# A change to a kernel

A Trainium2 kernel in Tile. Each change is traced through the code before it is run; then its result is given, and at the end why.

## The inputs

From the reference program:

~~~python
D_MODEL = 1024
BATCH = 1
SEQ = 512
DEPTH = 1
S5_WIDTH = 512
S5_GROUP = 16
S5_GROUPS = S5_WIDTH // S5_GROUP
S5_STATE = 64
S5_DT_MIN = 1e-3
S5_DT_MAX = 1e-1
DA_HEADS = 4
DA_HEAD_DIM = 64
DA_V_DIM = 2 * DA_HEAD_DIM
DA_QK_WIDTH = DA_HEADS * 2 * DA_HEAD_DIM
DA_V_WIDTH = DA_HEADS * DA_V_DIM
DA_SUBLN_EPS = 1e-5
Q_BLOCK = 128
RW_HEAD = 64
RW_WIDTH = 512
RW_HEADS = RW_WIDTH // RW_HEAD
RW_DECAY_LORA = 32
RW_A_LORA = 32
RW_V_LORA = 32
RW_G_LORA = 96
RW_LN_EPS = 64e-5
RW_SHIFT_WIDTH = 3 * RW_WIDTH + RW_DECAY_LORA + RW_A_LORA + RW_G_LORA
N_BRANCH = 3
BRANCH_WIDTH = 512
IN_S5_END = S5_WIDTH
IN_Q_END = IN_S5_END + DA_QK_WIDTH
IN_K_END = IN_Q_END + DA_QK_WIDTH
IN_V_END = IN_K_END + DA_V_WIDTH
IN_RW_END = IN_V_END + RW_SHIFT_WIDTH
N_IN = IN_RW_END + N_BRANCH * D_MODEL
RW_R_END = RW_WIDTH
RW_K_END = 2 * RW_WIDTH
RW_V_END = 3 * RW_WIDTH
RW_W_END = RW_V_END + RW_DECAY_LORA
RW_A_END = RW_W_END + RW_A_LORA
NORM_EPS = 1e-6
~~~

The reference program's inputs, by name, type and shape:

~~~text
x: float32 [1, 512, 1024]
norm1_g: float32 [1, 1024]
w_in: float32 [1, 1024, 6816]
s5_lambda_re: float32 [1, 32, 64]
s5_lambda_im: float32 [1, 32, 64]
s5_log_dt: float32 [1, 32]
s5_b_re: float32 [1, 32, 64, 16]
s5_b_im: float32 [1, 32, 64, 16]
s5_c_re: float32 [1, 32, 16, 64]
s5_c_im: float32 [1, 32, 16, 64]
s5_d: float32 [1, 512]
s5_w_glu: float32 [1, 512, 512]
da_q_gain: float32 [1, 2, 64]
da_k_gain: float32 [1, 2, 64]
da_lambda: float32 [1, 4, 64]
da_subln_g: float32 [1, 128]
rw_mu: float32 [1, 1696]
rw_w0: float32 [1, 512]
rw_w2: float32 [1, 32, 512]
rw_a0: float32 [1, 512]
rw_a2: float32 [1, 32, 512]
rw_g2: float32 [1, 96, 512]
rw_k_k: float32 [1, 512]
rw_k_a: float32 [1, 512]
rw_r_k: float32 [1, 8, 64]
rw_ln_g: float32 [1, 512]
rw_ln_b: float32 [1, 512]
rw_v0: float32 [0, 512]
rw_v1: float32 [0, 512, 32]
rw_v2: float32 [0, 32, 512]
w_branch: float32 [1, 3, 512, 1024]
w_out: float32 [1, 1024, 1024]
norm2_g: float32 [1, 1024]
w_ffn_in: float32 [1, 1024, 5632]
w_ffn_out: float32 [1, 2816, 1024]
~~~

## The kernel

This version passes the check below. Parts that the changes do not touch are left out, as marked.

~~~python
import math
from contextlib import ExitStack, contextmanager
import numpy as np
import concourse.bass as bass
import concourse.tile as tile
from concourse import mybir
from concourse._compat import with_exitstack
F32 = mybir.dt.float32
F32R = mybir.dt.float32r
I32 = mybir.dt.int32
AF = mybir.ActivationFunctionType
ALU = mybir.AluOpType
AX = mybir.AxisListType
PSUM = bass.MemoryType.PSUM
P = 128
T = 512
DM = 1024
DFF = 2816
KD = DM // P
KF = DFF // P
NPAIR = 4
CH = 64
NCH = T // CH
LAM_INIT = 0.8 - 0.6 * math.exp(-0.3 * 0)
NARENA = 14
NSPLIT = (6, 4, 4)
DECAY_C = 0.5 * math.exp(-0.5)
PCOLS = {}
# ... lines 29 to 34 left out
NPCOL = _at
CONSTS = {}
# ... lines 37 to 41 left out
NCONST = _at
def const_array():
    a = np.zeros((P, NCONST), np.float32)
    def put(name, v):
        o, c = CONSTS[name]
        a[: v.shape[0], o:o + c] = v
# ... lines 48 to 57 left out
    put("neg", np.where(i[None] <= i[:, None], 0.0, -1e30))
    put("scan", np.broadcast_to((np.arange(T) % CH != 0), (P, T)).astype(np.float32))
    put("wide", np.eye(P, 240))
    return a
class Slots:
    def __init__(self, what, pieces):
        self.what, self.free, self.live = what, list(pieces), []
        self.low = len(self.free)
    def get(self):
        assert self.free, f"no free {self.what}"
        t = self.free.pop(0)
        self.low = min(self.low, len(self.free))
        return t
class Env:
    def __init__(self, ctx, tc, consts, pcols):
        self.tc, self.nc = tc, tc.nc
        nc = self.nc
        self.n = 0
        self.cpool = ctx.enter_context(tc.tile_pool(name="cpool", bufs=1))
        self.bpool = ctx.enter_context(tc.tile_pool(name="bpool", bufs=NARENA))
        self.dpool = ctx.enter_context(tc.tile_pool(name="dpool", bufs=1, space=bass.MemoryType.DRAM))
        ppool = ctx.enter_context(tc.tile_pool(name="ppool", bufs=1, space=PSUM))
        self.rings = {}
        self.pools = {}
        arenas = [self.arena(f"ar{i}", F32, (P, 4 * T)) for i in range(NARENA)]
        def cut(a):
            return [x[:, q * T:(q + 1) * T] for x in a for q in range(4)]
        nb, nr, ns = NSPLIT
        self.pools["rwbig"] = Slots("rw big", arenas[:nb])
        self.pools["rw"] = Slots("rw slot", cut(arenas[nb:nb + nr]))
        self.early = cut(arenas[nb + nr:NARENA - 3])
        self.pools["s"] = Slots("slot", self.early + cut(arenas[NARENA - 3:]))
        banks = [ppool.tile([P, 512], F32, name=f"bank{i}") for i in range(8)]
        self.pools["pd"] = Slots("dense bank", banks[0:2])
        self.pools["prw"] = Slots("rw bank", banks[2:5])
        self.pools["ps"] = Slots("bank", banks[5:8])
        self.where = {}
        self.scopes = []
        self.cur = "s"
        self.const = self.cpool.tile([P, NCONST], F32, name="const")
        nc.sync.dma_start(self.const, consts)
        self.pcol = self.cpool.tile([P, NPCOL], F32, name="pcol")
        nc.sync.dma_start(self.pcol, pcols)
        self.ident = self.c("ident")
    def arena(self, name, dt, shape):
        return self.bpool.tile(list(shape), dt, tag="b", name=self.uid(name))
    def c(self, name):
        o, c = CONSTS[name]
        return self.const[:, o:o + c]
    def pc(self, name, j=0, n=1, rows=P):
        o, c = PCOLS[name]
        return self.pcol[0:rows, o + j:o + j + n]
    def uid(self, s):
        self.n += 1
        return f"{s}_{self.n}"
    def _take(self, pool, shape, keep):
        piece = self.pools[pool].get()
        rows, dims = shape[0], list(shape[1:])
        n = int(np.prod(dims))
        v = piece[0:rows, 0:n]
        if len(dims) > 1:
            names = "abcdefg"[:len(dims)]
            v = v.rearrange(f"p ({' '.join(names)}) -> p {' '.join(names)}", **dict(zip(names, dims)))
        self.where[id(v)] = (v, pool, piece)
        if not keep:
            self.scopes[-1].append(v)
        return v
    def free(self, *tiles):
        for v in tiles:
            _, pool, piece = self.where.pop(id(v))
            self.pools[pool].free.append(piece)
    def slot(self, name, shape=(P, T), keep=False):
        return self._take(self.cur, shape, keep)
    def big(self, name, shape):
        return self._take("rwbig", shape, True)
    def shrink(self):
        assert len(self.pools["s"].free) == 16
        self.pools["s"].free = [x for x in self.pools["s"].free if not any(x is y for y in self.early)]
    def bank(self, name):
        return self._take("prw" if self.cur == "rw" else "ps", (P, 512), False)
    def dense_bank(self):
        return self._take("pd", (P, T), True)
    def scope(self, pool=None):
        @contextmanager
        def cm():
            old, self.cur = self.cur, pool or self.cur
            self.scopes.append([])
            yield
            for v in self.scopes.pop():
                if id(v) in self.where:
                    self.free(v)
            self.cur = old
        return cm()
    def small(self, name, shape, dt=F32, bufs=3, tag=None):
        tag = tag or name
        ring = self.rings.setdefault(tag, [[], 0])
        if len(ring[0]) < bufs:
            ring[0].append(self.cpool.tile(list(shape), dt, name=self.uid(tag)))
        t = ring[0][ring[1] % bufs]
        ring[1] += 1
        return t
    def dram(self, name, shape):
        return self.dpool.tile(list(shape), F32, name=self.uid(name))
    def rsqrt(self, dst, src, mulc, addc, n):
        nc = self.nc
        x = self.small("rq_x", [P, n], tag=f"rqx{n}")
        nc.vector.tensor_scalar(x, src, mulc, addc, ALU.mult, ALU.add)
        yi = self.small("rq_i", [P, n], I32, tag=f"rqi{n}")
        nc.vector.tensor_scalar(yi, x.bitcast(I32), 1, None, ALU.arith_shift_right)
        nc.vector.tensor_scalar(yi, yi, -1.0, 1597463007.0, ALU.mult, ALU.add)
        y = yi.bitcast(F32)
        nc.vector.tensor_scalar(x, x, -0.5, None, ALU.mult)
        t = self.small("rq_t", [P, n], tag=f"rqt{n}")
        for it in range(3):
            nc.vector.tensor_tensor(t, y, y, ALU.mult)
            nc.vector.tensor_tensor(t, t, x, ALU.mult)
            o = dst if it == 2 else self.small("rq_y", [P, n], tag=f"rqy{n}")
            nc.vector.scalar_tensor_tensor(o, t, 1.5, y, ALU.add, ALU.mult)
            y = o
    def split(self, src, hi, lo, scale=None):
        nc = self.nc
        if scale is None:
            nc.scalar.copy(hi, src)
            nc.vector.tensor_tensor(lo, src, hi.bitcast(F32), ALU.subtract)
        else:
            nc.scalar.activation(hi, src, AF.Copy, scale=scale)
            nc.vector.scalar_tensor_tensor(lo, src, scale, hi.bitcast(F32), ALU.mult, ALU.subtract)
    def head_ss(self, ps, sq):
        for b in range(4):
            self.nc.tensor.matmul(ps[:, b, :], sq[:, b * P:(b + 1) * P], self.c("sel"), start=True, stop=True)
    def head_bc(self, ps, v):
        w = self.slot("hbc")
        self.nc.vector.tensor_copy(w.rearrange("p (g n) -> p g n", n=64), v.unsqueeze(2).broadcast_to([P, 8, 64]))
        for b in range(4):
            self.nc.tensor.matmul(ps[:, b * P:(b + 1) * P], w[:, b * P:(b + 1) * P], self.ident, start=True, stop=True)
        self.free(w)
class Rwkv:
    def __init__(self, E, lora):
        self.E = E
        nc = E.nc
        w2, a2, g2 = lora
        self.wl = E.cpool.tile([64, 2, 512], F32, name="rw_wl")
        nc.gpsimd.memset(self.wl, 0.0)
        nc.sync.dma_start(self.wl[0:32, 0], w2)
        nc.sync.dma_start(self.wl[32:64, 1], a2)
        self.wg = E.cpool.tile([96, 512], F32, name="rw_wg")
        nc.sync.dma_start(self.wg, g2)
        pc = E.pc
        self.om = E.cpool.tile([P, 14], F32, name="rw_om")
        o = PCOLS["mu_r"][0]
        nc.vector.tensor_scalar(self.om, E.pcol[:, o:o + 14], -1.0, 1.0, ALU.mult, ALU.add)
        self.half = E.cpool.tile([P, 12], F32, name="rw_half")
        nc.vector.tensor_scalar(self.half[:, 0:8], pc("w0", 0, 8), 0.5, None, ALU.mult)
        nc.vector.tensor_scalar(self.half[:, 8:12], pc("k_a", 0, 4), 0.5, None, ALU.mult)
        self.omka = E.cpool.tile([P, 4], F32, name="rw_omka")
        nc.vector.tensor_scalar(self.omka, self.half[:, 8:12], -1.0, 1.0, ALU.mult, ALU.add)
        self.r, self.k, self.v = [None] * 4, [None] * 4, [None] * 4
    def shift(self, ps, which, j=0, rows=P):
        E, nc = self.E, self.E.nc
        z = E.slot("z", (rows, T), keep=True)
        col = PCOLS["mu_" + which][0] + j
        oc = col - PCOLS["mu_r"][0]
        nc.scalar.activation(z, ps, AF.Identity, scale=self.om[0:rows, oc:oc + 1])
        nc.vector.scalar_tensor_tensor(z[:, 1:T], ps[:, 0:T - 1], E.pcol[0:rows, col:col + 1], z[:, 1:T],
                                       ALU.mult, ALU.add)
        return z
    def take(self, ps, which, j=0):
        nc = self.E.nc
        with self.E.scope("rw"):
            if which == "b":
                z = self.shift(ps, "b", 0, 64)
                nc.scalar.activation(z[0:32], z[0:32], AF.Tanh)
                self.zb = z
            elif which == "a":
# ... lines 232 to 234 left out
                self.zg = z
            else:
                getattr(self, which)[j] = self.shift(ps, which, j)
    def prep(self, p):
        with self.E.scope("rw"):
            return self._prep(p)
    def _prep(self, p):
        E, nc = self.E, self.E.nc
        hv = self.half
        cs = slice(p * P, (p + 1) * P)
        r, k, v = self.r[p], self.k[p], self.v[p]
        psw = E.bank("psw")
# ... lines 247 to 259 left out
        W = E.small("W", [P, NCH, CH + 1], bufs=2)
        nc.gpsimd.memset(W[:, :, 0:1], 1.0)
        cum3 = cum.rearrange("p (c t) -> p c t", t=CH)
        nc.scalar.activation(W[:, :, 1:CH + 1], cum3, AF.Exp, scale=-DECAY_C)
        wc = E.small("wc", [P, NCH], bufs=5)
        nc.gpsimd.tensor_copy(wc, W[:, :, CH])
        IW = E.slot("IW")
        nc.scalar.activation(IW, cum, AF.Exp, scale=DECAY_C)
        E.free(cum)
        kkn = E.slot("kkn")
        nc.vector.tensor_scalar(kkn, k, E.pc("k_k", p), None, ALU.mult)
        sq = E.slot("sq")
        nc.scalar.activation(sq, kkn, AF.Square)
        pss = E.bank("pss")
        E.head_ss(pss[:, 0:8].rearrange("p (b h) -> p b h", h=2), sq)
        E.free(sq)
        ri = E.small("ri", [P, 8])
        E.rsqrt(ri, pss[:, 0:8], 1.0, 0.0, 8)
        E.free(pss)
        nc.vector.tensor_scalar(ri, ri, 1e12, None, ALU.min)
        psb = E.bank("psb")
        E.head_bc(psb, ri)
        nc.vector.tensor_tensor(kkn, kkn, psb, ALU.mult)
        E.free(psb)
        ar = E.big("ar", (P, NCH, 2, 2, CH))
        kk3 = kkn.rearrange("p (c t) -> p c t", t=CH)
        r3 = r.rearrange("p (c t) -> p c t", t=CH)
        for h in range(2):
            me, ot = slice(64 * h, 64 * h + 64), slice(64 - 64 * h, 128 - 64 * h)
            nc.gpsimd.memset(ar[ot, :, h], 0.0)
            nc.gpsimd.tensor_tensor(ar[me, :, h, 0, :], kk3[me], W[me, :, 0:CH], ALU.mult)
            nc.gpsimd.tensor_tensor(ar[me, :, h, 1, :], r3[me], W[me, :, 1:CH + 1], ALU.mult)
        kb = E.small("kb", [P, NCH, 2, CH], bufs=1)
        IW3 = IW.rearrange("p (c t) -> p c t", t=CH)
        bt = E.slot("bt")
        nc.vector.scalar_tensor_tensor(bt, ta, 1.0, kkn, ALU.add, ALU.mult)
        E.free(kkn)
        nc.vector.scalar_tensor_tensor(kb[:, :, 1, :], bt.rearrange("p (c t) -> p c t", t=CH), -0.5, IW3,
                                       ALU.mult, ALU.mult)
        nc.vector.tensor_scalar(ta, ta, hv[:, 8 + p:9 + p], self.omka[:, p:p + 1], ALU.mult, ALU.add)
        km = bt
        nc.vector.tensor_tensor(km, k, ta, ALU.mult)
        E.free(k, ta)
        nc.vector.tensor_tensor(kb[:, :, 0, :], km.rearrange("p (c t) -> p c t", t=CH), IW3, ALU.mult)
        E.free(IW)
        nc.vector.scalar_tensor_tensor(r, r, E.pc("r_k", p), km, ALU.mult, ALU.mult)
        E.free(km)
        pbo = E.bank("pbo")
        nc.tensor.matmul(pbo, E.c("blk"), r, start=True, stop=True)
        E.free(r)
        bo = E.slot("bo", keep=True)
        nc.vector.tensor_tensor(bo, v, pbo, ALU.mult)
        E.free(pbo)
        ku = E.big("ku", (P, 2, NCH, P))
        kbT, uv = ku[:, 0], ku[:, 1]
        nc.gpsimd.memset(uv[64:128], 0.0)
        for q in range(2):
            pt = E.bank("pt")
            for c in range(4):
                nc.tensor.transpose(pt[:, c * P:(c + 1) * P], kb[:, 4 * q + c].rearrange("p a t -> p (a t)"), E.ident)
            nc.scalar.copy(kbT[:, 4 * q:4 * q + 4].rearrange("p c n -> p (c n)"), pt)
            E.free(pt)
            pv = E.bank("pv")
            for c in range(4):
                t0 = (4 * q + c) * CH
                nc.tensor.transpose(pv[0:CH, c * P:(c + 1) * P], v[:, t0:t0 + CH], E.ident)
            nc.scalar.copy(uv[0:64, 4 * q:4 * q + 4].rearrange("p c n -> p (c n)"), pv[0:CH])
            E.free(pv)
        E.free(v)
        aam = E.big("aam", (P, NCH, 2, 2, CH))
        msk = E.c("maa").unsqueeze(1).broadcast_to([P, 4, P])
        for q in range(4):
            pa = E.bank("pa")
            for c in range(2):
                cc = 2 * q + c
                nc.tensor.matmul(pa[:, c * 256:(c + 1) * 256], kb[:, cc].rearrange("p a t -> p (a t)"),
                                 ar[:, cc].rearrange("p h a t -> p (h a t)"), start=True, stop=True)
            nc.vector.tensor_tensor(aam[:, 2 * q:2 * q + 2].rearrange("p c h a t -> p (c h) (a t)"),
                                    pa.rearrange("p (u n) -> p u n", n=P), msk, ALU.mult)
            E.free(pa)
        return dict(wc=wc, ar=ar, bo=bo, kbT=kbT, ku=ku, uv=uv, aam=aam)
    def inverse(self, o):
        with self.E.scope("rw"):
            self._inverse(o)
    def _inverse(self, o):
        E, nc = self.E, self.E.nc
        V = nc.vector
        H = 64
        D = E.slot("D", (H, 16, 16))
        dd = E.dram("dd", [H, 16, 16])
        for b in range(4):
            src = o["aam"][64 + 16 * b:80 + 16 * b].rearrange("s c h a t -> s (c h) a t")[:, :, 0, 16 * b:16 * b + 16]
            nc.sync.dma_start(dd[16 * b:16 * b + 16].rearrange("u s t -> s u t"), src)
        nc.sync.dma_start(D, dd)
        XY = E.slot("XYd", (H, 2, 16, 16))
        X = XY[:, 0]
        nc.gpsimd.memset(X, 0.0)
        nc.gpsimd.memset(X.rearrange("p t c -> p (t c)")[:, 0:256:17], 1.0)
        tmp = E.slot("Xt", (H, 16, 16))
        for s in range(15):
            nt, ncol = 15 - s, s + 1
            tv = tmp[:, 0:nt, 0:ncol]
            V.tensor_tensor(tv, D[:, s, s + 1:16].unsqueeze(2).broadcast_to([H, nt, ncol]),
                            X[:, s, 0:ncol].unsqueeze(1).broadcast_to([H, nt, ncol]), ALU.mult)
            V.tensor_tensor(X[:, s + 1:16, 0:ncol], X[:, s + 1:16, 0:ncol], tv, ALU.add)
        V.tensor_copy(XY[:, 1], X.rearrange("p t c -> p c t"))
        dxy = E.dram("dxy", [H, 2, 16, 16])
        nc.sync.dma_start(dxy, XY)
        E.free(D, XY, tmp)
        xy = [E.slot("xy", (P, 8, CH), keep=True) for _ in range(2)]
        for q in range(2):
            nc.gpsimd.memset(xy[q], 0.0)
            for b in range(4):
                us = slice(16 * b + 8 * q, 16 * b + 8 * q + 8)
                for lo, ri in ((64, 0), (0, 1)):
                    nc.sync.dma_start(xy[q][lo + 16 * b:lo + 16 * b + 16, :, 16 * b:16 * b + 16],
                                      dxy[us, ri].rearrange("u t c -> t u c"))
        o["xy"] = xy
        B, R = slice(0, 64), slice(64, 128)
        a_ab = o["aam"][R].rearrange("s c h a t -> s (c h) a t")[:, :, 0, :]
        for li in range(2):
            lm = E.c("lev")[R, 64 * li:64 * li + 64]
            for q in range(2):
                t = xy[q]
                am = E.slot("am", (P, 8, CH))
                nc.gpsimd.tensor_tensor(am[R], a_ab[:, 8 * q:8 * q + 8], lm.unsqueeze(1).broadcast_to([64, 8, CH]), ALU.mult)
                pu = E.bank("pu")
                for u in range(8):
                    nc.tensor.matmul(pu[B, u * CH:(u + 1) * CH], am[R, u], t[R, u], start=True, stop=True)
                U = am
                nc.scalar.copy(U[B].rearrange("p u t -> p (u t)"), pu[B])
                E.free(pu)
                jobs = [(B, U, t)] + ([(R, t, U)] if li == 0 else [])
                pps = []
                for rows, lt, rt in jobs:
                    pp = E.bank("pi")
                    for u in range(8):
                        nc.tensor.matmul(pp[rows, u * CH:(u + 1) * CH], lt[B, u], rt[B, u], start=True, stop=True)
                    pps.append((rows, pp))
                for rows, pp in pps:
                    v = t[rows].rearrange("p u t -> p (u t)")
                    V.tensor_tensor(v, v, pp[rows], ALU.add)
                    E.free(pp)
                E.free(am)
    def chain(self, o):
        E, nc = self.E, self.E.nc
        B, R = slice(0, 64), slice(64, 128)
        Z = None
        with E.scope("rw"):
            y = o["y"] = E.slot("y", keep=True)
        aam, ar, uv, kbT, xy, wc = (o[n] for n in ("aam", "ar", "uv", "kbT", "xy", "wc"))
        for c in range(NCH):
            with E.scope("rw"):
                pt = E.bank("pT")
                for h in range(2):
                    d = pt[B, h * CH:(h + 1) * CH]
                    nc.tensor.matmul(d, aam[:, c, h, 0], uv[:, c, h * CH:(h + 1) * CH], start=True, stop=Z is None)
                    if Z is not None:
                        nc.tensor.matmul(d, ar[:, c, h, 0], Z, start=False, stop=True)
                ts = E.small("Ts", [P, 2 * CH], bufs=2)
                nc.scalar.copy(ts[B], pt[B, 0:2 * CH])
                pu = E.bank("pU")
                for h in range(2):
                    w = slice(h * CH, (h + 1) * CH)
                    nc.tensor.matmul(pu[R, w], xy[c // 4][B, 2 * (c % 4) + h], ts[B, w], start=True, stop=True)
                nc.vector.tensor_copy(uv[R, c], pu[R, 0:P])
                E.free(pt, pu)
                if c < NCH - 1:
                    pz = E.bank("pZ")
                    for h in range(2):
                        nc.tensor.matmul(pz[h * 64:(h + 1) * 64, 0:CH], kbT[:, c, h * 64:(h + 1) * 64],
                                         uv[:, c, h * CH:(h + 1) * CH], start=True, stop=True)
                py = E.bank("pY")
                for h in range(2):
                    d = py[h * 64:(h + 1) * 64, 0:CH]
                    nc.tensor.matmul(d, uv[:, c, h * CH:(h + 1) * CH], aam[:, c, h, 1], start=True, stop=Z is None)
                    if Z is not None:
                        nc.tensor.matmul(d, Z, ar[:, c, h, 1], start=False, stop=True)
                nc.scalar.copy(y[:, c * CH:(c + 1) * CH], py[:, 0:CH])
                if c < NCH - 1:
                    Zn = E.small("Z", [P, CH], bufs=4)
                    if Z is None:
                        nc.vector.tensor_scalar(Zn, pz[:, 0:CH], wc[:, c:c + 1], None, ALU.mult)
                    else:
                        nc.vector.scalar_tensor_tensor(Zn, pz[:, 0:CH], wc[:, c:c + 1], zw, ALU.mult, ALU.add)
                    Z = Zn
                    if c < NCH - 2:
                        zw = E.small("Zw", [P, CH], bufs=4)
                        nc.gpsimd.tensor_scalar(zw, Z, wc[:, c + 1:c + 2], None, ALU.mult)
        E.free(aam, ar, o["ku"], *xy)
    def finish(self, p, o, dst):
        E, nc = self.E, self.E.nc
        cs = slice(p * P, (p + 1) * P)
        with E.scope("rw"):
            pc = E.bank("pcen")
            nc.tensor.matmul(pc, E.c("cen"), o["y"], start=True, stop=True)
            yc, sq = o["y"], E.slot("ysq")
            nc.scalar.activation(sq, pc, AF.Square)
            nc.scalar.copy(yc, pc)
            pss = E.bank("pss")
            E.head_ss(pss[:, 0:8].rearrange("p (b h) -> p b h", h=2), sq)
            ri = E.small("ri", [P, 8])
            E.rsqrt(ri, pss[:, 0:8], 1.0 / 64, 64e-5, 8)
            E.free(pc, pss, sq)
            pb = E.bank("pb")
            E.head_bc(pb, ri)
            nc.vector.tensor_tensor(yc, yc, pb, ALU.mult)
            bo = o["bo"]
            nc.vector.scalar_tensor_tensor(bo, yc, E.pc("ln_g", p), bo, ALU.mult, ALU.add)
            pg = E.bank("pg")
            nc.tensor.matmul(pg, self.wg[:, cs], self.zg, start=True, stop=True)
            nc.vector.scalar_tensor_tensor(yc, bo, E.pc("ln_b", p), pg, ALU.add, ALU.mult)
            nc.sync.dma_start(dst, yc)
            E.free(bo, o["y"])
            if p == 3:
                E.free(self.zb, self.zg)
def _horner(nc, eng, q, r, coefs):
    nc.vector.tensor_scalar(q, r, coefs[0], coefs[1], ALU.mult, ALU.add)
    nc.vector.tensor_tensor(q, q, r, ALU.mult)
    for c in coefs[2:]:
        nc.vector.scalar_tensor_tensor(q, q, c, r, ALU.add, ALU.mult)
class S5:
    NJ, NK, L = 16, 64, 8
    def __init__(self, E, par, bri, cri):
        self.E, nc = E, E.nc
        self.par = E.cpool.tile([P, 3, 16], F32, name="s5_par")
        nc.sync.dma_start(self.par, par)
        self.bri, self.cri = bri, cri
    def t16(self, name, shape=(P, 16), dt=F32):
        return self.E.cpool.tile(list(shape), dt, name=self.E.uid("s5_" + name))
    def cmul(self, eng, orr, oi, ar, ai, br, bi, tmp):
        t0, t1 = tmp
        eng.tensor_tensor(orr, ar, br, ALU.mult)
        eng.tensor_tensor(t0, ai, bi, ALU.mult)
        eng.tensor_tensor(orr, orr, t0, ALU.subtract)
        eng.tensor_tensor(oi, ar, bi, ALU.mult)
        eng.tensor_tensor(t1, ai, br, ALU.mult)
        eng.tensor_tensor(oi, oi, t1, ALU.add)
    def exp_parts(self, x):
        nc = self.E.nc
        V = nc.vector
# ... lines 501 to 518 left out
    def params(self):
        with self.E.scope("s"):
            self._params()
    def _params(self):
        E, nc = self.E, self.E.nc
        self.b = E.slot("s5b", (P, 2, 16, 16))
        nc.sync.dma_start(self.b, self.bri)
        self.cc = E.slot("s5c", (P, 2, 16, 16), keep=True)
        nc.sync.dma_start(self.cc, self.cri)
        V = nc.vector
        tt, ts, stt = V.tensor_tensor, V.tensor_scalar, V.scalar_tensor_tensor
        lr, li, ld = self.par[:, 0], self.par[:, 1], self.par[:, 2]
        dt = self.t16("dt")
# ... lines 532 to 543 left out
        k, h, z = self.t16("k"), self.t16("h"), self.t16("z")
        ts(k, th, 1.0 / (2 * math.pi), 12582912.0, ALU.mult, ALU.add)
        ts(k, k, 12582912.0, None, ALU.subtract)
        c1 = 6.28125
        c2 = float(np.round((2 * math.pi - c1) * 2.0 ** 21) / 2.0 ** 21)
# ... lines 549 to 551 left out
        stt(h, k, -c3, h, ALU.mult, ALU.add)
        ts(h, h, 0.5, None, ALU.mult)
        tt(z, h, h, ALU.mult)
        f = math.factorial
# ... lines 556 to 558 left out
        _horner(nc, V, ch, z, [-1 / f(14), 1 / f(12), -1 / f(10), 1 / f(8), -1 / f(6), 1 / f(4), -1 / f(2)])
        ts(ch, ch, 1.0, None, ALU.add)
        cth, sth, s2h = self.t16("cth"), self.t16("sth"), self.t16("s2h")
        stt(sth, sh, 2.0, ch, ALU.mult, ALU.mult)
        stt(s2h, sh, 2.0, sh, ALU.mult, ALU.mult)
        ts(cth, s2h, -1.0, 1.0, ALU.mult, ALU.add)
        pr, pi = self.t16("pr", (P, 9, 16)), self.t16("pi", (P, 9, 16))
        V.memset(pr[:, 0], 1.0)
# ... lines 567 to 570 left out
        def bc(a, n):
            return a.unsqueeze(1).broadcast_to([P, n, 16])
        for n in (1, 2, 4):
            self.cmul(V, pr[:, n + 1:2 * n + 1], pi[:, n + 1:2 * n + 1], pr[:, 1:n + 1], pi[:, 1:n + 1],
# ... lines 575 to 577 left out
        for t in range(8):
            nc.gpsimd.tensor_copy(self.rr[:, t], pr[:, 7 - t])
            nc.gpsimd.tensor_copy(self.ri[:, t], pi[:, 7 - t])
        nr, den, t0 = self.t16("nr"), self.t16("den"), self.t16("t0")
        kr, ki = self.t16("kr"), self.t16("ki")
# ... lines 583 to 599 left out
        def bj(a):
            return a.unsqueeze(2).broadcast_to([P, 16, 16])
        self.cmul(V, bb[:, 0], bb[:, 1], bj(kr), bj(ki), self.b[:, 0], self.b[:, 1], (tb[:, 0], tb[:, 1]))
        self.bb = bb
# ... lines 604 to 609 left out
        for i in range(3):
            a, b = self.t16("ur"), self.t16("ui")
            tt(a, ui[-1], ui[-1], ALU.mult)
            ts(a, a, -2.0, 1.0, ALU.mult, ALU.add)
            stt(b, ur[-1], 2.0, ui[-1], ALU.mult, ALU.mult)
            ur.append(a)
# ... lines 616 to 619 left out
        tt(un, un, t0, ALU.add)
        ts(un, un, -0.5, 1.5, ALU.mult, ALU.add)
        tt(ur[-1], ur[-1], un, ALU.mult)
        tt(ui[-1], ui[-1], un, ALU.mult)
        self.ph = []
        for hf in range(2):
            tr, ti = E.slot("phr", (P, 8, 64), keep=True), E.slot("phi", (P, 8, 64), keep=True)
            js = slice(8 * hf, 8 * hf + 8)
            eng = nc.gpsimd
            eng.tensor_copy(tr[:, :, 0], ur[-1][:, js])
            eng.tensor_copy(ti[:, :, 0], ui[-1][:, js])
            tmp = E.slot("s5pt", (P, 2, 8, 32))
            n = 1
            while n < 64:
                def b8(a):
                    return a[:, :, n - 1:n].broadcast_to([P, 8, n])
                self.cmul(eng, tr[:, :, n:2 * n], ti[:, :, n:2 * n], tr[:, :, 0:n], ti[:, :, 0:n], b8(tr), b8(ti),
                          (tmp[:, 0, :, 0:n], tmp[:, 1, :, 0:n]))
                n *= 2
            self.ph.append((tr, ti))
        self.wide = E.cpool.tile([P, 240], F32R, name="s5_wide")
        nc.scalar.copy(self.wide, E.c("wide"))
        self.du = E.dram("s5du", [8, 512, 64])
        self.dy = E.dram("s5dy", [P, 32, 64])
    def take(self, ps, i):
        E, nc = self.E, self.E.nc
        with E.scope("s"):
            u = E.slot("uT", (P, 8, 64))
            nc.scalar.copy(u, ps.rearrange("p (k s) -> p s k", s=8))
            nc.sync.dma_start(self.du[:, i * P:(i + 1) * P].rearrange("s f k -> f s k"), u)
    def quarter(self, q):
        with self.E.scope("s"):
            self._quarter(q)
    def _quarter(self, q):
        E, nc = self.E, self.E.nc
        V, G = nc.vector, nc.gpsimd
        js = slice(4 * q, 4 * q + 4)
        def sh(n):
            return E.slot(n, (P, 4, 8, 16))
        def pw(a, o):
            return a[:, o:o + 8, js].rearrange("p s j -> p j s").unsqueeze(3).broadcast_to([P, 4, 8, 16])
        def mat(a):
            return a[:, js].unsqueeze(2).broadcast_to([P, 4, 8, 16])
        def fl(a):
            return a.rearrange("p j s c -> p (j s c)")
# ... lines 665 to 669 left out
        for ri in range(2):
# ... lines 671 to 673 left out
            et = E.slot("Et", (P, 4, P))
            nc.scalar.copy(et.rearrange("p j n -> p (j n)"), pe)
            E.free(pe)
            Et.append(et)
        cb = E.small("s5cb", [P, 2, 4, 2, 16], bufs=2)
        G.memset(cb, 0.0)
        for g in range(2):
            me = slice(64 * g, 64 * g + 64)
            G.tensor_copy(cb[me, 0, :, g], self.cc[me, 0, js])
            G.tensor_scalar(cb[me, 1, :, g], self.cc[me, 1, js], -1.0, None, ALU.mult)
        for j in range(4):
            for ri in range(2):
# ... lines 686 to 688 left out
        F = [sh("Fr"), sh("Fi")]
        t0 = sh("ft")
        a_r, a_i, c_r, c_i = pw(self.pr, 1), pw(self.pi, 1), mat(self.cc[:, 0]), mat(self.cc[:, 1])
        G.tensor_tensor(F[0], a_r, c_r, ALU.mult)
        G.tensor_tensor(t0, a_i, c_i, ALU.mult)
# ... lines 694 to 696 left out
        V.scalar_tensor_tensor(fl(F[1]), fl(F[1]), -1.0, fl(t0), ALU.mult, ALU.subtract)
        jj = E.small("s5j", [P, 2, P], F32R, bufs=2)
        E.split(pj[:, 0:P], jj[:, 0], jj[:, 1])
        E.free(pj, t0)
        M = [E.slot("M", (P, 4, 8, 16)) for _ in range(2)]
        for t4 in range(2):
            pm = E.bank("pM")
            for t in range(4):
                w = self.wide[:, 16 * (7 - 4 * t4 - t):16 * (7 - 4 * t4 - t) + P]
                for x in range(2):
                    nc.tensor.matmul(pm[:, t * P:(t + 1) * P], w, jj[:, x], start=x == 0, stop=x == 1)
            for g4, cp in ((0, nc.scalar.copy), (1, V.tensor_copy)):
                cp(M[g4][:, :, 4 * t4:4 * t4 + 4].rearrange("p g t c -> p t g c"),
                   pm.rearrange("p (t g c) -> p t g c", t=4, c=16)[:, :, 4 * g4:4 * g4 + 4])
            E.free(pm)
        U = E.slot("s5U", (P, 8, 64))
        nc.sync.dma_start(U, self.du.rearrange("s (c g) k -> (s c) g k", g=32)[:, 8 * q:8 * q + 8])
        pv = E.bank("pV")
        for ri in range(2):
# ... lines 716 to 720 left out
        both = [P, 2, 256]
        prb, pib = pr.unsqueeze(1).broadcast_to(both), pi.unsqueeze(1).broadcast_to(both)
        E.free(*Et)
        a, b = E.slot("md", (P, 2, 256)), E.slot("md", (P, 2, 256))
# ... lines 725 to 730 left out
        rt = E.slot("rho", (P, 2, 4, 64))
        G.tensor_copy(rt, self.rho8[:, js].unsqueeze(1).unsqueeze(3).broadcast_to([P, 2, 4, 64]))
        G.memset(rt[:, :, :, 0:1], 0.0)
        S = E.slot("sc", (P, 2, 256))
# ... lines 735 to 741 left out
        for ri, op in ((0, ALU.subtract), (1, ALU.add)):
            x = E.slot("s5X", (P, 4, 2, 64))
            G.memset(x, 0.0)
            for g in range(2):
                me = slice(64 * g, 64 * g + 64)
                G.tensor_tensor(x[me, :, g, 1:64], a4[me, ri, :, 0:63], b4[me, 1 - ri, :, 0:63], op)
            xs.append(x)
        py = E.bank("py")
        for j in range(4):
            d = py[:, j * P:(j + 1) * P]
            for ri in range(2):
                nc.tensor.matmul(d, F[ri][:, j].rearrange("p s c -> p (s c)"), xs[ri][:, j].rearrange("p g k -> p (g k)"),
                                 start=ri == 0, stop=False)
            for g in range(2):
                gi = 2 * j + g
                nc.tensor.matmul(d[:, g * 64:(g + 1) * 64], M[gi // 4][:, gi % 4].rearrange("p t c -> p (t c)"),
                                 U[:, gi], start=False, stop=g == 1)
        E.free(a, b, S)
        yl = E.slot("yl")
        nc.scalar.copy(yl, py)
        if q == 3:
            E.free(self.cc, self.bb, *[t for p in self.ph for t in p])
        nc.sync.dma_start(self.dy[:, 8 * q:8 * q + 8], yl.rearrange("p (g k) -> p g k", k=64))
    def gelu(self, gh, gl):
        E, nc = self.E, self.E.nc
        V, G = nc.vector, nc.gpsimd
        self.dg = E.dram("s5dg", [512, T])
        for i in range(4):
            with E.scope("s"):
                y = E.slot("s5y", (P, 8, 64))
                nc.sync.dma_start(y, self.dy.rearrange("(t c) g k -> t (c g) k", c=16)[:, i * P:(i + 1) * P].rearrange("t f k -> f t k"))
                y = y.rearrange("p t k -> p (t k)")
                u = E.slot("s5u2", (P, 8, 64))
                nc.sync.dma_start(u, self.du[:, i * P:(i + 1) * P].rearrange("s f k -> f s k"))
                u = u.rearrange("p t k -> p (t k)")
                V.scalar_tensor_tensor(y, u, E.pc("d", i), y, ALU.mult, ALU.add)
# ... lines 778 to 783 left out
                E.split(y, gh[:, i], gl[:, i])
                nc.sync.dma_start(self.dg[i * P:(i + 1) * P], y)
    def finish(self, i, ps, dst):
        E, nc = self.E, self.E.nc
        with E.scope("s"):
            t, y = E.slot("glu"), E.slot("gluy")
            nc.sync.dma_start(y, self.dg[i * P:(i + 1) * P])
            nc.scalar.activation(t, ps, AF.Tanh, scale=0.25)
            nc.vector.scalar_tensor_tensor(t, t, 1.0, y, ALU.add, ALU.mult)
            nc.sync.dma_start(dst, t)
class Attn:
    def __init__(self, E, lam):
        self.E, nc = E, E.nc
        lv = E.cpool.tile([P, 4, 64], F32, name="da_lv")
        nc.sync.dma_start(lv, lam.partition_broadcast(P))
        pr = E.cpool.tile([P, 2, 64], F32, name="da_pr")
        l4 = lv.rearrange("p (a b) d -> p a b d", b=2)
        nc.vector.tensor_tensor(pr, l4[:, :, 0], l4[:, :, 1], ALU.mult)
        sm = E.cpool.tile([P, 2], F32, name="da_sm")
        nc.vector.tensor_reduce(sm, pr, AX.X, ALU.add)
        nc.scalar.activation(sm, sm, AF.Exp)
        self.nlam = E.cpool.tile([P, 1], F32, name="da_nlam")
        nc.vector.tensor_tensor(self.nlam, sm[:, 1:2], sm[:, 0:1], ALU.subtract)
        nc.vector.tensor_scalar(self.nlam, self.nlam, -LAM_INIT, None, ALU.add)
        self.gg = E.cpool.tile([P, 1], F32, name="da_gg")
        nc.vector.tensor_tensor(self.gg, E.pc("qg"), E.pc("kg"), ALU.mult)
        self.sg = E.cpool.tile([P, 1], F32, name="da_sg")
        nc.vector.tensor_scalar(self.sg, E.pc("sg"), 1.0 - LAM_INIT, None, ALU.mult)
    def rms(self, ps, name):
        E, nc = self.E, self.E.nc
        sq = E.slot("dsq")
        nc.scalar.activation(sq, ps, AF.Square)
        pss = E.bank("dss")
        E.head_ss(pss[:, 0:8].rearrange("p (b h) -> p b h", h=2), sq)
        r = E.small(name, [P, 8], bufs=2)
        E.rsqrt(r, pss[:, 0:8], 1.0 / 64, 1e-6, 8)
        E.free(sq, pss)
        return r
    def take_q(self, ps):
        E, nc = self.E, self.E.nc
        with E.scope("s"):
            q = E.slot("qT", keep=True)
            nc.scalar.copy(q, ps)
            r = self.rms(ps, "rq")
        rq, nrq = E.small("rq8", [P, 8], bufs=2), E.small("nrq8", [P, 8], bufs=2)
        nc.vector.tensor_scalar(rq, r, 0.125, None, ALU.mult)
        nc.vector.tensor_scalar(nrq, r, -0.125, None, ALU.mult)
        self.q = (q, rq, nrq)
    def take_k(self, ps):
        E, nc = self.E, self.E.nc
        with E.scope("s"):
            k = E.slot("kT", keep=True)
            nc.scalar.activation(k, ps, AF.Copy, scale=self.gg)
            r = self.rms(ps, "rk")
            pb = E.bank("kb")
            E.head_bc(pb, r)
            nc.vector.tensor_tensor(k, k, pb, ALU.mult)
        self.k = k
    def take_v(self, ps):
        E, nc = self.E, self.E.nc
        with E.scope("s"):
            v = E.slot("dv")
            nc.scalar.copy(v, ps)
            pt = E.bank("vt")
            for b in range(4):
                nc.tensor.transpose(pt[:, b * P:(b + 1) * P], v[:, b * P:(b + 1) * P], E.ident)
            vt = E.slot("vtok", (P, 4, P), keep=True)
            nc.scalar.copy(vt.rearrange("p b n -> p (b n)"), pt)
        self.v = vt
    def head(self, dst):
        with self.E.scope("s"):
            self._head(dst)
        self.E.free(self.q[0], self.k, self.v)
    def _head(self, dst):
        E, nc = self.E, self.E.nc
# ... lines 859 to 903 left out
        pt = E.bank("ot")
# ... lines 905 to 907 left out
        nc.scalar.activation(y, pt, AF.Copy, scale=self.sg)
        nc.sync.dma_start(dst, y)
WB = (3, 5)
KB = 4
class Dense:
    def __init__(self, E):
        self.E = E
    def block(self, ps, w, nk, ncol, hi, lo, first=True, last=True, eng=None):
        E, nc = self.E, self.E.nc
        def piece(tag, dt, n):
            return E.small(tag, [P, KB * P], dt, bufs=n)[:, 0:nk * ncol].rearrange("p (k n) -> p k n", n=ncol)
        raw, wh, wl = piece("wr", F32, WB[0]), piece("wh", F32R, WB[1]), piece("wl", F32R, WB[1])
        nc.sync.dma_start(raw, w)
        nc.scalar.copy(wh, raw)
        (eng or nc.vector).tensor_tensor(wl, raw, wh.bitcast(F32), ALU.subtract)
        for k in range(nk):
            nc.tensor.matmul(ps, wh[:, k], hi(k), start=first and k == 0, stop=False)
            nc.tensor.matmul(ps, wh[:, k], lo(k), start=False, stop=False)
            nc.tensor.matmul(ps, wl[:, k], hi(k), start=False, stop=last and k == nk - 1)
    def __call__(self, w, nk, hi, lo, take, ncol=P, eng=None):
        E = self.E
        bank = E.dense_bank()
        ps = bank[0:ncol]
        w = w.rearrange("p (k n) -> p k n", n=ncol)
        for k0 in range(0, nk, KB):
            n = min(KB, nk - k0)
            self.block(ps, w[:, k0:k0 + n], n, ncol, lambda k: hi(k0 + k), lambda k: lo(k0 + k),
                       first=k0 == 0, last=k0 + n == nk, eng=eng)
        r = take(ps)
        E.free(bank)
        return r
# ... lines 939 to 959 left out
def trunk_kernel(ctx: ExitStack, tc: tile.TileContext, A, outT):
    nc = tc.nc
    E = Env(ctx, tc, A["consts"], A["pcols"])
    E.ones = E.cpool.tile([P, 1], F32, name="ones")
    nc.gpsimd.memset(E.ones, 1.0)
    dense = Dense(E)
    act_hi = E.cpool.tile([P, KD, T], F32R, name="act_hi")
    act_lo = E.cpool.tile([P, KD, T], F32R, name="act_lo")
# ... lines 968 to 979 left out
    def proj(w, take, ncol=P, eng=None):
        return dense(w, KD, h_hi, h_lo, take, ncol, eng)
    w_in = A["w_in"]
    s5 = S5(E, A["s5_par"], A["s5_b"], A["s5_c"])
    rw = Rwkv(E, (A["w2"], A["a2"], A["g2"]))
# ... lines 985 to 988 left out
    def gate(n):
        def take(ps):
            with E.scope("s"):
                t = E.slot("gate")
                nc.scalar.activation(t, ps, AF.Tanh, scale=0.5)
                nc.sync.dma_start(gates[state["gate"]], t)
        for _ in range(n):
            proj(w_in[28 + state["gate"]], take)
            state["gate"] += 1
    def rw_in(p):
        for j, nm in enumerate("krv"):
            proj(w_in[4 + 3 * p + j], lambda ps: rw.take(ps, nm, p))
    def att(h):
        proj(w_in[16 + 3 * h], da.take_q)
        proj(w_in[17 + 3 * h], da.take_k)
        proj(w_in[18 + 3 * h], da.take_v)
        da.head(ydr[1][h])
    prs = [None] * 4
    def prep(p):
        prs[p] = rw.prep(p)
    def chain(p):
        rw.chain(prs[p])
        rw.finish(p, prs[p], ydr[2][p])
# ... lines 1012 to 1096 left out
            def take_g(ps):
                nc.scalar.activation(t, ps, AF.Tanh, scale=0.5)
                nc.vector.scalar_tensor_tensor(t, t, 1.0, ps, ALU.add, ALU.mult)
# ... lines 1100 to 1102 left out
    def take_out(d):
        def f(ps):
            nc.vector.tensor_tensor(x2[d], x2[d], ps, ALU.add)
            nc.sync.dma_start(outT[d * P:(d + 1) * P], x2[d])
        return f
    for d in range(KD):
        dense(A["w_ffn_out"][d], KF, lambda k: ah[k], lambda k: al[k], take_out(d))
def host_arrays(inputs):
    I = {k: np.asarray(v) for k, v in inputs.items()}
    def tiles(w, cols):
        nk = w.shape[0] // P
        return np.ascontiguousarray(w[:, cols].reshape(nk, P, len(cols)).transpose(1, 0, 2)).reshape(P, nk * len(cols))
    def stack(w, lists):
        return np.stack([tiles(w, c) for c in lists])
    def run(a, n):
        return np.arange(a, a + n)
# ... lines 1119 to 1131 left out
    def put(name, v):
        o, c = PCOLS[name]
        v = np.asarray(v).reshape(-1)
        if v.size < P * c:
            pc[:v.size, o] = v
        else:
            pc[:, o:o + c] = v.reshape(c, P).T
# ... lines 1139 to 1145 left out
    def gp(a):
        a = a.reshape((16, 2, 64) + a.shape[2:])
        a = np.moveaxis(a, 0, 2)
        return a.reshape((P, 16) + a.shape[3:])
# ... lines 1150 to 1170 left out
def kernel(**inputs):
# ... lines 1172 to 1175 left out
    for name, a in host_arrays(inputs).items():
        a = np.ascontiguousarray(a)
        arrays["in_" + name] = a
        args[name] = nc.dram_tensor("in_" + name, a.shape, mybir.dt.from_np(a.dtype), kind="ExternalInput").ap()
    out = nc.dram_tensor("out_T", (DM, T), F32, kind="ExternalOutput").ap()
# ... lines 1181 to 1185 left out
~~~

## The check

Each version is built for the chip and then run in the instruction-level simulator with its race detector on. The run must end, and the outputs must be finite and agree with the reference within bounds. A version can fail by a data race, a semaphore race, a deadlock, NaN or inf, wrong values, a read of memory that it has not written, or a refusal by the build. The simulator fills memory that was never written with NaN and refuses most reads of bytes that still belong to an earlier tile. Tile gives a tile its slot at its first write; tiles of one tag take their slots in the order in which the code first writes them, while other ready work may be reordered; a deadlock over slots is found when the kernel is built.

## Change 1, to the kernel above

~~~diff
--- before.py
+++ after.py
@@ -83,7 +83,7 @@
         def cut(a):
             return [x[:, q * T:(q + 1) * T] for x in a for q in range(4)]
         nb, nr, ns = NSPLIT
-        self.pools["rwbig"] = Slots("rw big", arenas[:nb])
+        self.pools["rwbig"] = Slots("rw big", [x[:, q * 2 * T:(q + 1) * 2 * T] for x in arenas[:nb] for q in range(2)])
         self.pools["rw"] = Slots("rw slot", cut(arenas[nb:nb + nr]))
         self.early = cut(arenas[nb + nr:NARENA - 3])
         self.pools["s"] = Slots("slot", self.early + cut(arenas[NARENA - 3:]))
@@ -149,7 +149,7 @@
             self.cur = old
         return cm()
     def small(self, name, shape, dt=F32, bufs=3, tag=None):
-        tag = tag or name
+        tag = f"{tag or name}_{self.cur}"
         ring = self.rings.setdefault(tag, [[], 0])
         if len(ring[0]) < bufs:
             ring[0].append(self.cpool.tile(list(shape), dt, name=self.uid(tag)))
@@ -281,14 +281,11 @@
         E.head_bc(psb, ri)
         nc.vector.tensor_tensor(kkn, kkn, psb, ALU.mult)
         E.free(psb)
-        ar = E.big("ar", (P, NCH, 2, 2, CH))
+        ar = E.big("ar", (P, NCH, 2, CH))
         kk3 = kkn.rearrange("p (c t) -> p c t", t=CH)
         r3 = r.rearrange("p (c t) -> p c t", t=CH)
-        for h in range(2):
-            me, ot = slice(64 * h, 64 * h + 64), slice(64 - 64 * h, 128 - 64 * h)
-            nc.gpsimd.memset(ar[ot, :, h], 0.0)
-            nc.gpsimd.tensor_tensor(ar[me, :, h, 0, :], kk3[me], W[me, :, 0:CH], ALU.mult)
-            nc.gpsimd.tensor_tensor(ar[me, :, h, 1, :], r3[me], W[me, :, 1:CH + 1], ALU.mult)
+        nc.gpsimd.tensor_tensor(ar[:, :, 0], kk3, W[:, :, 0:CH], ALU.mult)
+        nc.gpsimd.tensor_tensor(ar[:, :, 1], r3, W[:, :, 1:CH + 1], ALU.mult)
         kb = E.small("kb", [P, NCH, 2, CH], bufs=1)
         IW3 = IW.rearrange("p (c t) -> p c t", t=CH)
         bt = E.slot("bt")
@@ -310,8 +307,7 @@
         bo = E.slot("bo", keep=True)
         nc.vector.tensor_tensor(bo, v, pbo, ALU.mult)
         E.free(pbo)
-        ku = E.big("ku", (P, 2, NCH, P))
-        kbT, uv = ku[:, 0], ku[:, 1]
+        kbT, uv = E.big("kbT", (P, NCH, P)), E.big("uv", (P, NCH, P))
         nc.gpsimd.memset(uv[64:128], 0.0)
         for q in range(2):
             pt = E.bank("pt")
@@ -326,18 +322,21 @@
             nc.scalar.copy(uv[0:64, 4 * q:4 * q + 4].rearrange("p c n -> p (c n)"), pv[0:CH])
             E.free(pv)
         E.free(v)
-        aam = E.big("aam", (P, NCH, 2, 2, CH))
+        aam = [E.big("aam", (P, 4, 2, 2, CH)) for _ in range(2)]
         msk = E.c("maa").unsqueeze(1).broadcast_to([P, 4, P])
         for q in range(4):
             pa = E.bank("pa")
             for c in range(2):
                 cc = 2 * q + c
-                nc.tensor.matmul(pa[:, c * 256:(c + 1) * 256], kb[:, cc].rearrange("p a t -> p (a t)"),
-                                 ar[:, cc].rearrange("p h a t -> p (h a t)"), start=True, stop=True)
-            nc.vector.tensor_tensor(aam[:, 2 * q:2 * q + 2].rearrange("p c h a t -> p (c h) (a t)"),
+                for h in range(2):
+                    rows = slice(64 * h, 64 * h + 64)
+                    nc.tensor.matmul(pa[:, (2 * c + h) * P:(2 * c + h + 1) * P], kb[rows, cc].rearrange("p a t -> p (a t)"),
+                                     ar[rows, cc].rearrange("p a t -> p (a t)"), start=True, stop=True)
+            q2 = 2 * (q % 2)
+            nc.vector.tensor_tensor(aam[q // 2][:, q2:q2 + 2].rearrange("p c h a t -> p (c h) (a t)"),
                                     pa.rearrange("p (u n) -> p u n", n=P), msk, ALU.mult)
             E.free(pa)
-        return dict(wc=wc, ar=ar, bo=bo, kbT=kbT, ku=ku, uv=uv, aam=aam)
+        return dict(wc=wc, ar=ar, bo=bo, kbT=kbT, uv=uv, aam=aam)
     def inverse(self, o):
         with self.E.scope("rw"):
             self._inverse(o)
@@ -347,9 +346,10 @@
         H = 64
         D = E.slot("D", (H, 16, 16))
         dd = E.dram("dd", [H, 16, 16])
-        for b in range(4):
-            src = o["aam"][64 + 16 * b:80 + 16 * b].rearrange("s c h a t -> s (c h) a t")[:, :, 0, 16 * b:16 * b + 16]
-            nc.sync.dma_start(dd[16 * b:16 * b + 16].rearrange("u s t -> s u t"), src)
+        for q in range(2):
+            for b in range(4):
+                src = o["aam"][q][64 + 16 * b:80 + 16 * b].rearrange("s c h a t -> s (c h) a t")[:, :, 0, 16 * b:16 * b + 16]
+                nc.sync.dma_start(dd[16 * b + 8 * q:16 * b + 8 * q + 8].rearrange("u s t -> s u t"), src)
         nc.sync.dma_start(D, dd)
         XY = E.slot("XYd", (H, 2, 16, 16))
         X = XY[:, 0]
@@ -376,13 +376,13 @@
                                       dxy[us, ri].rearrange("u t c -> t u c"))
         o["xy"] = xy
         B, R = slice(0, 64), slice(64, 128)
-        a_ab = o["aam"][R].rearrange("s c h a t -> s (c h) a t")[:, :, 0, :]
+        a_ab = [t[R].rearrange("s c h a t -> s (c h) a t")[:, :, 0, :] for t in o["aam"]]
         for li in range(2):
             lm = E.c("lev")[R, 64 * li:64 * li + 64]
             for q in range(2):
                 t = xy[q]
                 am = E.slot("am", (P, 8, CH))
-                nc.gpsimd.tensor_tensor(am[R], a_ab[:, 8 * q:8 * q + 8], lm.unsqueeze(1).broadcast_to([64, 8, CH]), ALU.mult)
+                nc.gpsimd.tensor_tensor(am[R], a_ab[q], lm.unsqueeze(1).broadcast_to([64, 8, CH]), ALU.mult)
                 pu = E.bank("pu")
                 for u in range(8):
                     nc.tensor.matmul(pu[B, u * CH:(u + 1) * CH], am[R, u], t[R, u], start=True, stop=True)
@@ -412,10 +412,10 @@
             with E.scope("rw"):
                 pt = E.bank("pT")
                 for h in range(2):
-                    d = pt[B, h * CH:(h + 1) * CH]
-                    nc.tensor.matmul(d, aam[:, c, h, 0], uv[:, c, h * CH:(h + 1) * CH], start=True, stop=Z is None)
+                    d, hr = pt[B, h * CH:(h + 1) * CH], slice(h * 64, (h + 1) * 64)
+                    nc.tensor.matmul(d, aam[c // 4][:, c % 4, h, 0], uv[:, c, h * CH:(h + 1) * CH], start=True, stop=Z is None)
                     if Z is not None:
-                        nc.tensor.matmul(d, ar[:, c, h, 0], Z, start=False, stop=True)
+                        nc.tensor.matmul(d, ar[hr, c, 0], Z[hr], start=False, stop=True)
                 ts = E.small("Ts", [P, 2 * CH], bufs=2)
                 nc.scalar.copy(ts[B], pt[B, 0:2 * CH])
                 pu = E.bank("pU")
@@ -431,10 +431,11 @@
                                          uv[:, c, h * CH:(h + 1) * CH], start=True, stop=True)
                 py = E.bank("pY")
                 for h in range(2):
-                    d = py[h * 64:(h + 1) * 64, 0:CH]
-                    nc.tensor.matmul(d, uv[:, c, h * CH:(h + 1) * CH], aam[:, c, h, 1], start=True, stop=Z is None)
+                    hr = slice(h * 64, (h + 1) * 64)
+                    d = py[hr, 0:CH]
+                    nc.tensor.matmul(d, uv[:, c, h * CH:(h + 1) * CH], aam[c // 4][:, c % 4, h, 1], start=True, stop=Z is None)
                     if Z is not None:
-                        nc.tensor.matmul(d, Z, ar[:, c, h, 1], start=False, stop=True)
+                        nc.tensor.matmul(d, Z[hr], ar[hr, c, 1], start=False, stop=True)
                 nc.scalar.copy(y[:, c * CH:(c + 1) * CH], py[:, 0:CH])
                 if c < NCH - 1:
                     Zn = E.small("Z", [P, CH], bufs=4)
@@ -446,7 +447,7 @@
                     if c < NCH - 2:
                         zw = E.small("Zw", [P, CH], bufs=4)
                         nc.gpsimd.tensor_scalar(zw, Z, wc[:, c + 1:c + 2], None, ALU.mult)
-        E.free(aam, ar, o["ku"], *xy)
+        E.free(*aam, ar, kbT, uv, *xy)
     def finish(self, p, o, dst):
         E, nc = self.E, self.E.nc
         cs = slice(p * P, (p + 1) * P)
~~~

### Trace

1. Hunks in order.
- `rwbig`: six arenas cut into 12 pieces of 1024 fp32.
- `small`: the ring tag gains `self.cur`.
- `ar` becomes (P,8,2,64), with no zeroed halves; two GpSimd writes over 128 partitions.
- `ku` becomes `kbT` and `uv`, each (P,8,128).
- `aam` becomes two (P,4,2,2,64) tiles; bank `pa` gets four K=64 matmuls on `rows`.
- `_inverse`: the `dd` DMAs and `a_ab` are indexed by q.
- `chain`: the `pt` and `py` matmuls take `ar[hr]` and `Z[hr]`; the frees are renamed.

2. Do the pieces suffice? `ar` = 8·2·64, `kbT` = `uv` = 8·128, each `aam` = 4·2·2·64: all 1024, equal to a piece. One prep takes 5 pieces. Six whole pieces at 3 per prep allowed two live preps; two now need 10 of 12. `E.free(*aam, ar, kbT, uv, *xy)` returns all five, each the object `_take` registered under `id(v)`.

3. Does the new tag overflow SBUF? Per partition: arenas 14·8192 = 114688 B, `act_hi` and `act_lo` 32768 B, dense rings (3+5+5)·2048 = 26624 B, `wl` 4096, `wg` 2048, `kb` 4096, `W` 4160.
- `rsqrt` rings now exist for "rw" and "s": four tags × 3 × 32 B, under 0.5 KiB extra.
- Dense rings would double if `block` ran under "rw". `take` opens and closes its scope after the `block` loop, and the printed `rw_in`, `att` and `gate` call `proj` outside any scope, so the tag is `wr_s`.
- NCONST and the trunk lines are left out; the total cannot be formed.

4. Is `ar` right? The old code wrote `ar[me, :, h, 0]` = `kk3[me]·W[me, :, 0:CH]` and `ar[me, :, h, 1]` = `r3[me]·W[me, :, 1:CH + 1]`, zero on `ot`. The new `ar[p, c, a]` holds the same value for the head that owns partition p. Shapes: `ar[:, :, 0]`, `kk3` and `W[:, :, 0:CH]` are all [128,8,64], in SBUF, legal on GpSimd. The two writes cover the whole tile before the first read. The removed memsets carried only write-after-read waits on the piece, which the new writes acquire themselves.

5. The `pa` matmuls, values. q=0: (c,h) = (0,0),(0,1),(1,0),(1,1) write columns 0, 128, 256, 384, each 128 wide. The old column order was c·256 + (h a t), the same layout. The old K=128 product with zeroed rows equals the K=64 product on `rows`. lhsT `kb[rows, cc]` is [64,128], rhs `ar[rows, cc]` is [64,128], both starting at partition 0 or both at 64. Each has `start=True, stop=True` and nothing accumulates, so cleared written-bits lose no data. Destination: q=0 gives `aam[0][:, 0:2]`, q=1 `aam[0][:, 2:4]`, q=3 `aam[1][:, 2:4]`; chunk cc lands at `aam[cc//4][:, cc%4]`, as `chain` reads it.

6. The `pa` matmuls, bank access. Do two row tiles write one bank at once?
- h=0 reads partitions 0–63: tile row 0. h=1 reads partitions 64–127: tile row 64.
- Both have M=128, so both write all four quadrants of the one bank `pa`, at different columns.
- The Trainium skill, "PSUM — Partial Sum Buffer", states that different row tiles may not access one bank at the same time, that software must synchronise them, and that such writes within one tiling mode raise the collision error. Disjoint columns give no protection, since the unit is bank × quadrant.
- The Trainium skill, "TensorE: Matmul & The Clock Gate", states that matmuls in distinct row groups run concurrently, starting a few ns apart. Program order of start and end does not prevent overlap.
- Tile gives two TensorE instructions queue order only; a separate PSUM tile for each would separate the row tiles. Here `pa = E.bank("pa")` is taken once per q, outside the h loop.
- No instruction stands between the four matmuls, and no other engine touches `pa` until the masking `tensor_tensor`. The h=1 matmul's operands come from the same `kb` and `ar` writes as h=0's, so no extra wait holds it.
- The unchanged `pu` loop in `_inverse` uses rows R for all eight writes, and each `pp` job has its own bank with rows B: one row tile per bank. The old `pa` used a single K=128 tile.

The new pair (c=0,h=0), (c=0,h=1) is an unsynchronised cross-row-tile write to one bank, already at q=0 of the first prep.

7. The `dd` DMAs. `src` is 16 partitions × 8 (c h) × 16. The destination `dd[16b+8q : 16b+8q+8]` rearranged is [16,8,16]. b=0,q=0 gives rows 0–7; b=0,q=1 rows 8–15; b=3,q=1 rows 56–63. The old index 16b + (c h) with c = 4q + c' equals 16b + 8q + (c' h). All 64 rows are written once, and Tile makes the load of `D` wait on all eight. `a_ab[q]` is [64,8,64], equal to the old slice `8q:8q+8`.

8. `chain`, bank `pt`. c=0: Z is None, only K=128 matmuls. c=1 to 7, in order:
- h=0: K=128 start on columns 0–63, then `ar[0:64]`, `Z[0:64]` accumulate.
- h=1: K=128 start on columns 64–127 clears the bank's bits after group 0 has ended, then `ar[64:128]`, `Z[64:128]` accumulate on bits just set.
Values agree with the zero-padded form: out [64,64], K limited to the head's rows. The tiles at row 0 and row 64 both write partitions 0–63 of `pt`, with a full-height matmul between them. The Trainium skill does not say whether mixed tile sizes overlap; this is a possible second conflict, later than step 6.

9. `chain`, bank `py`. h=0 writes partitions 0–63, h=1 partitions 64–127, so the two heads occupy different quadrants. lhsT `Z[hr]` [64,64] and rhs `ar[hr, c, 1]` [64,64] share their start partition. `Z` is fully written by `Zn` over 128 partitions before c=1 reads it. The "Z_rw" and "Zw_rw" rings keep `bufs=4`.

10. `uv[64:128]` is still zeroed by the memset and `uv[0:64]` and `kbT` are filled for q=0,1, so the K=128 reads find written bytes.

11. Weighing. Indices, shapes, frees and values close in steps 2, 4, 5, 7, 9 and 10. Space grows slightly, with the trunk unseen. The fault in step 6 is structural: back-to-back matmuls from row tiles 0 and 64 write the same bank and quadrants with queue order only, in every prep, before `_inverse` or `chain` runs. Step 8 ranks second. The operands are legal one by one, so the build is expected to succeed, and the race detector is expected to report a PSUM bank conflict on `pa`.

Verdict before the run: it fails with a data race (chance of passing: 17 in 100).

### Result

The version failed with a data race.

~~~text
PsumBankConflict: PSUM bank conflict (core 0): PE WRITE(bank2_82) and the earlier PE WRITE(bank2_82) both use PSUM bank 2, partitions 0-31, and nothing orders them: the earlier instruction is PE instruction #221 and engine PE is only synchronized with PE instructions through #220. PSUM collision: two Tensor Engine matmuls from different row tiles (stationary operands at SBUF partitions 0 and 64, tiling mode 64x128) write the same PSUM bank quadrant (partitions 0-127 and 0-127) without ordering. The PE array runs different row tiles of one tiling mode concurrently; on trn2 this is NRT error 1004 (PSUM_COLLISION) at 4 or more fp32 columns per matmul and silently wrong sums at 1-2 columns.
Prior Instruction I-511 :  PE Matmult wait:S[Pool_49]>=105 out=[dt.float32@bank2_82_set:[[512, 128], [1, 128]]] in=[dt.float32@ar0_1_66_set:[[2048, 64], [1, 128]], dt.float32@kb_rw_79_481_set:[[1024, 64], [1, 128]]] start_tensor_calc=True stop_tensor_calc=True tile_size=(64, 128) tile_position=(0, 0)  update:S[PE_49]++1
Current Instruction I-512 :  PE Matmult out=[dt.float32@bank2_82_set+128:[[512, 128], [1, 128]]] in=[dt.float32@ar0_1_66_set+131072:[[2048, 64], [1, 128]], dt.float32@kb_rw_79_481_set+65536:[[1024, 64], [1, 128]]] start_tensor_calc=True stop_tensor_calc=True tile_size=(64, 128) tile_position=(64, 0) 
~~~

## Trying a fix

Step 6 found it: I-511 (PE #221, `tile_position=(0, 0)`) and I-512 (`(64, 0)`, offset +128) are the h=0 and h=1 matmuls into `pa`, bank 2; PE is synchronized only through #220. Row tiles of one tiling mode that write the same quadrants with nothing to order them each need their own bank, also in step 8's `pt`.

~~~diff
--- before.py
+++ after.py
@@ -325,16 +325,15 @@
         aam = [E.big("aam", (P, 4, 2, 2, CH)) for _ in range(2)]
         msk = E.c("maa").unsqueeze(1).broadcast_to([P, 4, P])
-        for q in range(4):
-            pa = E.bank("pa")
-            for c in range(2):
-                cc = 2 * q + c
-                for h in range(2):
-                    rows = slice(64 * h, 64 * h + 64)
-                    nc.tensor.matmul(pa[:, (2 * c + h) * P:(2 * c + h + 1) * P], kb[rows, cc].rearrange("p a t -> p (a t)"),
+        for q in range(2):
+            for h in range(2):
+                rows = slice(64 * h, 64 * h + 64)
+                pa = E.bank("pa")
+                for c in range(4):
+                    cc = 4 * q + c
+                    nc.tensor.matmul(pa[:, c * P:(c + 1) * P], kb[rows, cc].rearrange("p a t -> p (a t)"),
                                      ar[rows, cc].rearrange("p a t -> p (a t)"), start=True, stop=True)
-            q2 = 2 * (q % 2)
-            nc.vector.tensor_tensor(aam[q // 2][:, q2:q2 + 2].rearrange("p c h a t -> p (c h) (a t)"),
-                                    pa.rearrange("p (u n) -> p u n", n=P), msk, ALU.mult)
-            E.free(pa)
+                nc.vector.tensor_tensor(aam[q][:, :, h].rearrange("p c a t -> p c (a t)"),
+                                        pa.rearrange("p (u n) -> p u n", n=P), msk, ALU.mult)
+                E.free(pa)
         return dict(wc=wc, ar=ar, bo=bo, kbT=kbT, uv=uv, aam=aam)
     def inverse(self, o):
@@ -411,12 +410,13 @@
         for c in range(NCH):
             with E.scope("rw"):
-                pt = E.bank("pT")
+                ts = E.small("Ts", [P, 2 * CH], bufs=2)
                 for h in range(2):
-                    d, hr = pt[B, h * CH:(h + 1) * CH], slice(h * 64, (h + 1) * 64)
+                    pt = E.bank("pT")
+                    d, hr = pt[B, 0:CH], slice(h * 64, (h + 1) * 64)
                     nc.tensor.matmul(d, aam[c // 4][:, c % 4, h, 0], uv[:, c, h * CH:(h + 1) * CH], start=True, stop=Z is None)
                     if Z is not None:
                         nc.tensor.matmul(d, ar[hr, c, 0], Z[hr], start=False, stop=True)
-                ts = E.small("Ts", [P, 2 * CH], bufs=2)
-                nc.scalar.copy(ts[B], pt[B, 0:2 * CH])
+                    nc.scalar.copy(ts[B, h * CH:(h + 1) * CH], d)
+                    E.free(pt)
                 pu = E.bank("pU")
                 for h in range(2):
@@ -424,5 +424,5 @@
                     nc.tensor.matmul(pu[R, w], xy[c // 4][B, 2 * (c % 4) + h], ts[B, w], start=True, stop=True)
                 nc.vector.tensor_copy(uv[R, c], pu[R, 0:P])
-                E.free(pt, pu)
+                E.free(pu)
                 if c < NCH - 1:
                     pz = E.bank("pZ")
~~~

Each `pa` bank now takes four chunks of one head, so one row tile; the masking read orders any reuse. `aam[q][:, :, h]` receives the same values. In `chain` each head has its own `pt`, copied into its half of `ts`; the three rw banks suffice and SBUF use is unchanged. The remaining risk is a space total in left-out lines, or a conflict between full-height and half-height matmuls in one accumulation group. Chance of passing: 84 in 100.

The patched version passed the check.

The run confirms the `pa` repair in the simulator: one row tile fills each bank, and the masking read orders its reuse. This cures the fault; the patched version was not run on a chip. The `pt` split passed too, but no run shows that it was needed, so "also in step 8's `pt`" is unproven. It gives up the shared `pt` bank and the single copy into `ts`.

## Why change 1 failed

The rule comes from the Trainium skill, "PSUM — Partial Sum Buffer": two row tiles of one tiling mode may not write one bank quadrant unordered. The original loop shared `pa` too, but zeroed `ar[ot, :, h]` allowed one K=128 matmul per chunk, a single row tile. A chip would be harmed too: skill page and message agree on error 1004 at four or more fp32 columns, and these matmuls write 128.

The trace in hindsight. Step 6 decided it and holds: the bank taken outside the h loop, row tiles 0 and 64, all quadrants, no wait on the second matmul.

Step 3 could not form the SBUF total and rested on left-out trunk lines for the `wr_s` tag; step 2's two live preps also depend on unprinted trunk order. The patched version keeps the pieces and the tags and passed, which settles both for the check. Step 8's doubt about `pt` stays open: the first run stopped earlier, and the patched version gives each head its own `pt` bank. The changed lines that steps 4, 7 and 9 examine stand in the patched version as they were, so its pass supports those steps.

To carry over. When matmuls take their operands from different row tiles, as when a zero-padded K=128 matmul is split into K=64 matmuls on partitions 0–63 and 64–127, check whether the row tiles write the same PSUM bank and quadrants. Disjoint columns do not protect them, and Tile gives them queue order only, so give each row tile its own bank, or its own quadrants of the bank, as the two heads have in `py`.
